# A change to a kernel

A Trainium2 kernel in raw Bass. Each change is traced through the code before it is run; then its result is given, and at the end why.

## The inputs

From the reference program:

~~~python
D_MODEL = 1024
BATCH = 1
SEQ = 512
DEPTH = 1
D_MIX = D_MODEL
D_A = D_MIX // 2
D_B = D_MIX - D_A
HEAD_A = 64
G_A = D_A // HEAD_A
HEAD_B = 64
H_B = D_B // HEAD_B
CHUNK = 128
DECAY_RANK = 64
ICLR_RANK = 64
LN_EPS = 1e-5
GN_EPS = 64e-5
ALPHA = (2 * DEPTH) ** 0.25
BETA = (8 * DEPTH) ** -0.25
N_COLS_A = 3 * D_A
N_COLS_B = 4 * D_B + DECAY_RANK + ICLR_RANK
N_COLS = N_COLS_A + N_COLS_B
DEPTH_2 = 2
N_MIXERS = 2
N_MLA = (DEPTH_2 + 1) // 2
N_HGRN = DEPTH_2 // 2
MLA_HEADS = 8
MLA_Q_LORA = 512
MLA_KV_LORA = 256
MLA_NOPE = 128
MLA_ROPE = 64
MLA_V = 128
ROPE_BASE = 10000.0
ATTN_BLOCK = 128
HGRN_HEADS = 8
HGRN_DK = D_MODEL // HGRN_HEADS
HGRN_DV = D_MODEL // HGRN_HEADS
HGRN_CHUNK = 32
D_FF = 4 * D_MODEL
EPS = 1e-6
_drawn_inputs = setup_inputs
def setup_inputs(seed=0):
    out = dict(first_inputs(seed))
    for name, value in second_inputs(seed + 1).items():
        if name != "x":
            out[name + "_2"] = value
    return out
def setup_inputs(seed=0):
    import zlib
    import numpy as np
    out = dict(_drawn_inputs(seed))
    spreads = {}
    factors = {'ln_v_g': 7.281,
     'ln_v_b': 28.845,
     'gn_g': 4.516,
     'gn_b': 3.895,
     'hgrn_lb_logits_2': 8.0,
     'b_spatial': 3.641}
    for name, (base, spread) in spreads.items():
        noise = np.random.default_rng([zlib.crc32(name.encode()), seed]).standard_normal(out[name].shape)
        drawn = base * np.exp(spread * noise) if base else spread * noise
        out[name] = __import__('jax').numpy.asarray(drawn.astype(out[name].dtype))
    for name, factor in factors.items():
        out[name] = (out[name] * factor).astype(out[name].dtype)
    return out
~~~

## The kernel

This version passes the check below. Parts that the changes do not touch are left out, as marked.

~~~python
from contextlib import ExitStack
import numpy as np
import concourse.bass as bass
from concourse import mybir
F32 = mybir.dt.float32
F32R = mybir.dt.float32r
I32 = mybir.dt.int32
ALU = mybir.AluOpType
ACT = mybir.ActivationFunctionType
AX = mybir.AxisListType.X
P = 128
def block_kernel(nc, x, c, w_ada, b_ada, w_in, mu_b, ln_v_g, ln_v_b, w_spatial, b_spatial, w0, w_up, a0, a_up,
# ... lines 13 to 18 left out
    DA = D // 2
    JA = DA // P
    HB = 64
    NH = DA // HB
    CH = 64
    NCH = T // CH
# ... lines 25 to 28 left out
    QL = mla_q_norm.shape[1] // P
    KVL = mla_kv_norm.shape[1] // P
# ... lines 31 to 36 left out
    with ctx:
# ... lines 38 to 40 left out
        def at(name, kb, shape, dt=F32):
            placed[name] = nc.alloc_sbuf_tensor_at(name, shape, dt, offset=base + int(kb * 1024))
            return placed[name]
        def sem(name):
            return ctx.enter_context(nc.semaphore(name))
# ... lines 46 to 62 left out
        MOD = at("mod", 140.25, [P, 24])
        SMALL = at("small", 140.375, [P, 96])
        CST = at("consts", 140.75, [P, 8])
# ... lines 66 to 81 left out
        RKVG = at("rkvg", 72, [P, 4 * JA, T])
# ... lines 83 to 86 left out
        ICL = at("iclr_a", 173, [P, JA, T])
        KKN = at("kk_norm", 181, [P, JA, T])
# ... lines 89 to 91 left out
        AR = [at(f"ar_ops{n}", 40 + 2 * n, [P, JA, 2 * CH]) for n in range(3)]
        BK = at("bk_ops", 46, [P, JA, 2 * CH])
# ... lines 94 to 106 left out
        SELT = at("head_spread", 201.5, [NH, JA, P])
        HST = at("head_stats", 203.5, [NH, T])
        ID2 = at("ident_halves", 114.75, [P, CH])
        EL = at("e_incl", 115, [P, JA, CH])
        ENL = at("e_neg", 116, [P, JA, CH])
        EX = at("e_excl", 117, [P, JA, CH])
# ... lines 113 to 125 left out
        CQ = at("latents", 141, [P, QL + KVL, T])
# ... lines 127 to 171 left out
        PB = [ctx.enter_context(nc.psum_tensor(f"bank{n}", [P, 512], F32)) for n in range(8)]
        rows, col_of = [], {}
        for name, src, n in (("gains", norm_gains.rearrange("l a (k p) -> (l a k) p", p=P), 8 * KT),
# ... lines 175 to 186 left out
                             ("q_norm", mla_q_norm.rearrange("l (k p) -> (l k) p", p=P), QL),
                             ("kv_norm", mla_kv_norm.rearrange("l (k p) -> (l k) p", p=P), KVL),
# ... lines 189 to 204 left out
        H0 = I0 + QL + KVL + 1
# ... lines 206 to 217 left out
        w_hi, w_lo = sem("w_hi"), sem("w_lo")
        job_done = sem("job_done")
# ... lines 220 to 226 stand in the diff
        v_turned = sem("v_turned")
        v_gelu, v_ms, v_sd, v_ready = sem("v_gelu"), sem("v_ms"), sem("v_sd"), sem("v_ready")
# ... lines 229 to 239 stand in the diff
                                                                                     "nd", "tok"))
# ... lines 241 to 254 stand in the diff
            sem("h_q"), sem("h_r"), sem("h_s"), sem("h_mx"), sem("h_exp"), sem("h_pn"), sem("h_pt"), sem("h_ptr"),
            sem("h_o"), sem("h_or"))
# ... lines 257 to 267 left out
        def mla_pipeline(engine, step):
            step(0, 0, None, None)
            with engine.Fori(0, HEADS // 2 - 1) as g:
                for s in range(2):
                    step(g * 2 + 1 + s, 1 - s, g * 2 + s, s)
            step(HEADS - 1, 1, HEADS - 2, 0, last=True)
            step(None, None, HEADS - 1, 1)
# ... lines 275 to 281 left out
        def following(k):
            return (k + 1) & (NCH - 1)
        def rwkv_pipeline(engine, step):
            step(0, 0, None, None, None, None)
            step(1, 1, 0, 0, None, None)
            with engine.Fori(0, (NCH - 2) // 3) as g:
                for n in range(3):
                    step(g * 3 + 2 + n, (2 + n) % 3, g * 3 + 1 + n, (1 + n) % 3, g * 3 + n, n)
            step(None, None, NCH - 1, (NCH - 1) % 3, NCH - 2, (NCH - 2) % 3)
            step(None, None, None, None, NCH - 1, (NCH - 1) % 3)
# ... lines 292 to 302 left out
        @block.sync
        def _(sp):
# ... lines 305 to 311 stand in the diff
                sp.dma_start(ADA[:, n % 2], ada_v[:, :, n * T:(n + 1) * T]).then_inc(ada_loaded[n % 2], 16)
            def load(c0, src, r=0, kt=8, m=P):
                if c0 >= 2:
                    sp.wait_ge(w_lo, c0 - 1 + r)
                sp.dma_start(WR[:, c0 % 2, 0:kt, 0:m], src).then_inc(w_loaded[c0 % 2], 16)
            with sp.Fori(1, (O0 - 1) // 2) as i:
                for s in range(2):
                    load(A0 + 2 + s, w_in_v[:, :, bass.ds(i * 2 * P + s * P, P)], (i - 1) * 2)
            load(O0 - 1, w_in_v[:, :, (O0 - 1) * P:O0 * P])
            with sp.Fori(0, KT // 2) as i:
                for s in range(2):
                    load(O0 + s, w_out_v[:, :, bass.ds(i * 2 * P + s * P, P)], i * 2)
            for j in range(QL + KVL):
                load(I0 + j, mla_in_v[:, :, j * P:(j + 1) * P])
            load(H0 - 1, mla_in_v[:, :, (QL + KVL) * P:(QL + KVL) * P + ROPE], m=ROPE)
            with sp.Fori(0, HEADS) as h:
                load(H0, uq_v[:, :, bass.ds(h * (NOPE + ROPE), NOPE)], h * 4, kt=QL)
                load(H0 + 1, uq_v[:, :, bass.ds(h * (NOPE + ROPE) + NOPE, ROPE)], h * 4, kt=QL, m=ROPE)
                load(H0 + 2, ukv_v[:, :, bass.ds(h * 2 * P, P)], h * 4, kt=KVL)
                load(H0 + 3, ukv_v[:, :, bass.ds(h * 2 * P + P, P)], h * 4, kt=KVL)
            with sp.Fori(0, KT // 2) as i:
                for s in range(2):
                    load(V0 + s, mla_o_v[:, :, bass.ds(i * 2 * P + s * P, P)], i * 2)
            def load_mlp(l, j0):
                with sp.Fori(0, NQ) as q:
                    with sp.Fori(0, KT // 2) as i:
                        for s in range(2):
                            load(j0 + s, w1_v[l][:, :, bass.ds(q * D + i * 2 * P + s * P, P)], q * 2 * KT + i * 2)
                    with sp.Fori(0, KT // 2) as i:
                        for s in range(2):
                            load(j0 + KT + s, w2_v[l][:, bass.ds(q * KT, KT), bass.ds(i * 2 * P + s * P, P)],
                                 q * 2 * KT + i * 2)
            load_mlp(0, F0)
            with sp.Fori(1, HEADS + 1) as h1:
                for j, part in enumerate((1, 0, 2, 3)):
                    load(G0 + j, hg_in_v[:, :, bass.ds(h1 * P + (part * D - P), P)], h1 * 4 - 4)
            with sp.Fori(0, KT // 2) as i:
                for s in range(2):
                    load(W0 + s, hg_o_v[:, :, bass.ds(i * 2 * P + s * P, P)], i * 2)
            load_mlp(1, E0)
            out_v = out[0].rearrange("(t p) d -> p t d", p=P)
            sp.wait_ge(out_h, TT)
            sp.dma_start(out_v[:, :, 0:T], OTOK[:, :, 0:T]).then_inc(stored, 16)
            sp.wait_ge(out_r, TT)
            sp.dma_start(out_v[:, :, T:2 * T], OTOK[:, :, T:2 * T]).then_inc(stored, 16)
            sp.wait_ge(stored, 32)
        @block.gpsimd
        def _(gp):
# ... lines 360 to 362 left out
            gp.memset(CST[:, 0:1], 1e-5)
            gp.memset(CST[:, 1:2], 1e-12)
            gp.memset(CST[:, 2:3], 64e-5)
            gp.memset(CST[:, 3:4], 1e-6)
            gp.memset(CST[:, 4:5], float(np.pi / 2))
# ... lines 368 to 399 left out
            gp.affine_select(out=WSP[:, :, :], in_=WSP[:, :, :], compare_op=ALU.is_ge, fill=0.0, base=0,
                             pattern=[[0, NH], [-1, P]], channel_multiplier=1).then_inc(wsp_masked, 1)
# ... lines 402 to 416 left out
            gp.memset(SELT[:, :, :], 1.0)
# ... lines 418 to 422 left out
            sel_f = SELT[:, :, :].rearrange("h j p -> h (j p)")
            gp.affine_select(out=sel_f, in_=sel_f, compare_op=ALU.is_ge, fill=0.0, base=0,
                             pattern=[[1, JA * P]], channel_multiplier=-HB)
# ... lines 426 to 432 stand in the diff
            gp.drain()
            for half in range(2):
# ... lines 435 to 440 left out
            for half in range(2):
# ... lines 442 to 447 left out
                gp.drain()
                gp.affine_select(out=md, in_=md, compare_op=ALU.is_ge, fill=0.0, base=15,
# ... lines 450 to 455 stand in the diff
            gp.memset(CMASK[:, :], 0.0)
            gp.drain()
            gp.affine_select(out=CMASK[:, :], in_=CMASK[:, :], compare_op=ALU.is_ge, fill=NEG, base=0,
                             pattern=[[-1, P]], channel_multiplier=1).then_inc(const_pool, 1)
            for j in range(QL + KVL):
# ... lines 461 to 464 left out
            with gp.Fori(0, HEADS) as h:
                low(H0, h * 4, kt=QL)
                low(H0 + 1, h * 4, kt=QL, m=ROPE)
                low(H0 + 2, h * 4, kt=KVL)
                low(H0 + 3, h * 4, kt=KVL)
# ... lines 470 to 509 left out
        def _(pe):
# ... lines 511 to 535 left out
            def modulation(n):
                pe.wait_ge(ada_part, n + 1)
# ... lines 538 to 591 left out
            for g in range(NH):
# ... lines 593 to 600 left out
            for j in range(JA):
                for t in range(TT):
                    for a in range(2):
                        g = 2 * j + a
                        mm = pe.matmul(PB[2 + j][a * HB:(a + 1) * HB, t * P:(t + 1) * P],
                                       VC[:, t * NH + g, :], WSPT[:, g, :], start=True, stop=True)
# ... lines 607 to 617 left out
            pe.wait_ge(kk_sq, 1)
            pe.wait_ge(lr_sig, 2)
            pe.wait_ge(sel_ready, 1)
            for j in range(JA):
                mm = pe.matmul(PB[6][0:NH, :], SEL[:, j, :], SQB[:, j, :], start=(j == 0), stop=(j == JA - 1))
            mm.then_inc(kk_ss, 1)
            pe.wait_ge(rk_ready, 1)
# ... lines 625 to 633 stand in the diff
            def hs(h, bank):
                return PB[bank][h % 2 * HB:h % 2 * HB + HB, h // 2 * HB:(h // 2 + 1) * HB]
# ... lines 636 to 639 left out
            def step(k1, s1, k2, s2, k3, s3):
                if k1 is not None:
                    hold((ch_ops, k1 + 1), (ch_vs, k1 + 1))
                    for j in range(JA):
                        pe.transpose(PB[6][:, j * P:(j + 1) * P], VS[:, j, :], IDENT[:, :])
                if k2 is not None:
                    hold((pw_dve, k2 * 4 + 3), (pw_act, k2 * 3 + 3))
                    each(0, X1T, TD).then_inc(pw_pe, 1)
                if k1 is not None:
                    for h, j, p in heads():
                        pe.matmul(PB[1 + h % 2][:, j * P:(j + 1) * P], BK[p:p + HB, j, :], AR[s1][p:p + HB, j, :],
                                  start=True, stop=True)
                    for h, j, p in heads():
                        mm = pe.matmul(hs(h, 3), AR[s1][p:p + HB, j, 0:CH], BK[p:p + HB, j, p:p + CH],
                                       start=True, stop=True)
                    mm.then_inc(ch_g, 1)
                    if k3 is not None:
                        hold((in_dve, k3 * 3 + 3))
                    for j in range(JA):
                        mm = pe.transpose(PB[5][:, j * P:(j + 1) * P], BK[:, j, :], IDENT[:, :])
                    mm.then_inc(ch_t, 1)
                if k2 is not None:
                    hold((pw_dve, k2 * 4 + 4))
                    each(0, NOT, TDF).then_inc(in_pe, 1)
                if k3 is not None:
                    hold((s_new, k3 + 1), (y_read, k3 + 1))
                    for h, j, p in heads():
                        mm = pe.matmul(hs(h, 4), AR[s3][p:p + HB, j, 0:CH], S[p:p + HB, j, :],
                                       start=True, stop=True)
                    mm.then_inc(z_done, 1)
                    for h, j, p in heads():
                        pe.matmul(PB[7][p:p + HB, j * HB:(j + 1) * HB], S[p:p + HB, j, :],
                                  AR[s3][p:p + HB, j, CH:P], start=(j == 0), stop=False)
# ... lines 673 to 677 left out
                if k2 is not None:
# ... lines 679 to 682 left out
                if k3 is not None:
                    hold((z_read, k3 + 1), (in_dve, k3 * 3 + 3))
                    each(4, TTM, ZS[s3]).then_inc(u_done, 1)
                if k1 is not None:
                    if k2 is not None:
                        hold((in_dve, k2 * 3 + 1))
                    for h, j, p in heads():
                        mm = pe.matmul(hs(h, 0), GA[CH - p:P - p, h, :], UV[s1][CH - p:P - p, h, :], start=True,
# ... lines 691 to 697 left out
                if k2 is not None:
                    hold((in_dve, k2 * 3 + 1), (in_act, k2 * 2 + 1))
# ... lines 700 to 703 left out
                if k3 is not None:
                    hold((u_read, k3 + 1))
                    for h, j, p in heads():
                        pe.matmul(PB[7][p:p + HB, (JA + j) * HB:(JA + j + 1) * HB], BKT[s3][:, j, p:p + HB],
                                  UV[s3][:, h, :], start=False, stop=False)
                    for h, j, p in heads():
                        mm = pe.matmul(PB[7][p:p + HB, j * HB:(j + 1) * HB], UV[s3][:, h, :], GR[s3][:, h, :],
# ... lines 711 to 716 left out
                if k2 is not None:
                    hold((in_dve, k2 * 3 + 2), (in_act, k2 * 2 + 2))
                    each(5, F2, Y1).then_inc(in_pe, 1)
            rwkv_pipeline(pe, step)
            pe.wait_ge(y_read, NCH + 1)
            for j in range(JA):
                mm = pe.matmul(PB[2 + j][:, :], BONES[:, :], YT[:, j, :], start=True, stop=True)
            mm.then_inc(gn_pe, 1)
            pe.wait_ge(gn_dve, 1)
# ... lines 726 to 734 stand in the diff
                        job(c0 + s, i * 2, fr, i * 2 + s + 1, hi=hi, lo=lo)
            two_jobs(O0, free["o"], "out")
# ... lines 737 to 749 left out
            two_jobs(I0, free["mi"], "mla")
            norm_sum()
            for j in range(2, QL + KVL):
                job(I0 + j, 0, free["mi"], j + 1)
            norm_sum()
            job(H0 - 1, 0, free["mi"], QL + KVL + 1, m=ROPE)
            norm_sum(SQK, 3)
            pe.wait_ge(const_pool, 2)
            def step(n, sn, o, so, last=False):
# ... lines 759 to 787 left out
                if n is not None:
                    job(H0, n * 4, h_q, n * 3 + 1, kt=QL, hi=CQH, lo=CQL, ready=(cq_lo, 0) if o is None else None)
# ... lines 790 to 796 left out
                if o is None:
                    pe.wait_ge(kr_ready, 1)
                if n is not None:
                    job(H0 + 1, n * 4, h_q, n * 3 + 1, kt=QL, m=ROPE, hi=CQH, lo=CQL)
# ... lines 801 to 805 left out
                if o is None:
                    pe.wait_ge(cq_lo, QL + KVL)
                if n is not None:
                    job(H0 + 2, n * 4, h_q, n * 3 + 2, kt=KVL, hi=CQH, lo=CQL, k0=QL)
# ... lines 810 to 925 left out
        def _(act):
# ... lines 927 to 943 left out
            for k in range(KT):
                act.activation(AH[:, k, :], XH[:, k, :], ACT.Identity, scale=MOD[:, KT + k:KT + k + 1],
                               bias=MOD[:, k:k + 1]).then_inc(act_hi, 1)
# ... lines 947 to 964 left out
            def shifted(i, s):
                high(B0 + 1 + s, i * 2)
                act.wait_ge(job_done, B0 + 1 + s + i * 2)
                act.wait_ge(p_free, i * 2 + s + 1)
                act.activation(PR[:, s, 1:T + 1], PB[(B0 + s) % 2][:, :], ACT.Copy).then_inc(p_copied, 1)
# ... lines 970 to 973 left out
            act.activation(SMALL[:, 64:96], SMALL[:, 32:64], ACT.Sqrt, scale=1.0 / HB, bias=CST[:, 0:1])\
# ... lines 975 to 979 left out
            high(O0)
# ... lines 981 to 987 stand in the diff
                act.activation(SIG[:, j, :], PB[(6 + j) % 8][:, :], ACT.Sigmoid, bias=col("w0", j))
            act.drain()
            act.sem_inc(lr_sig, 1)
            for j in range(JA):
                act.wait_ge(lr_done, JA + j + 1)
                act.activation(ICL[:, j, :], PB[2 + j][:, :], ACT.Sigmoid, bias=col("a0", j))
            act.drain()
# ... lines 995 to 1001 stand in the diff
            def prepare(k):
                t0 = bass.ds(k * CH, CH)
                act.activation(EL[:, :, :], CS[:, :, t0], ACT.Exp, scale=-KAPPA)
                act.activation(ENL[:, :, :], CS[:, :, t0], ACT.Exp, scale=KAPPA)
                act.activation(EX[:, :, :], SIG[:, :, t0], ACT.Exp, scale=-KAPPA)
                act.drain()
                act.sem_inc(ch_exp, 1)
            def values(k):
                for half in range(2):
                    act.activation(VS[:, :, half * CH:(half + 1) * CH],
                                   RKVG[:, 2 * JA:3 * JA, bass.ds(k * CH, CH)], ACT.Copy)
                act.drain()
                act.sem_inc(ch_vs, 1)
# ... lines 1015 to 1020 stand in the diff
                        rows_ = slice((1 - a) * CH, (2 - a) * CH)
                        act.activation(UV[s1][rows_, a::2, :],
                                       PB[6][rows_, :].rearrange("p (h d) -> p h d", d=HB)[:, a::2, :], ACT.Copy)
                    act.activation(BKT[s1][:, :, :].rearrange(flat), PB[5][:, :], ACT.Copy)
                    act.drain()
                    act.sem_inc(ch_tok, 1)
                    act.wait_ge(pw_pe, k1 * 4 + 1)
                    act.activation(X1T[:, :, :].rearrange(flat), PB[2][:, 0:JA * CH], ACT.Copy).then_inc(pw_act, 1)
                    values(following(k1))
                if k2 is not None:
                    act.wait_ge(in_pe, k2 * 4 + 2)
                    act.activation(FMT[:, :, :].rearrange(flat), PB[5][:, 0:JA * CH], ACT.Copy)
                    act.activation(TDT[:, :, :].rearrange(flat), PB[6][:, 0:JA * CH], ACT.Copy)
                    act.drain()
                    act.sem_inc(in_act, 1)
                if k1 is not None:
                    act.wait_ge(mv_done, k1 + 1)
                    act.activation(ZS[s1][:, :, :].rearrange(flat), PB[0][:, 0:JA * CH], ACT.Copy).then_inc(mv_read, 1)
                if k1 is not None:
                    act.wait_ge(pw_pe, k1 * 4 + 2)
                    act.activation(X1T[:, :, :].rearrange(flat), PB[2][:, 0:JA * CH], ACT.Copy).then_inc(pw_act, 1)
                if k2 is not None:
                    act.wait_ge(in_pe, k2 * 4 + 3)
                    act.activation(F2[:, :, :].rearrange(flat), PB[5][:, 0:JA * CH], ACT.Copy).then_inc(in_act, 1)
                if k3 is not None:
                    act.wait_ge(s_new, k3 + 2)
                    act.activation(YT[:, :, bass.ds(k3 * CH, CH)],
                                   PB[7][:, 0:JA * CH].rearrange("p (j t) -> p j t", j=JA), ACT.Copy)\
                        .then_inc(y_read, 1)
                if k1 is not None:
                    act.wait_ge(pw_pe, k1 * 4 + 3)
                    act.activation(X1T[:, :, :].rearrange(flat), PB[2][:, 0:JA * CH], ACT.Copy).then_inc(pw_act, 1)
            prepare(0)
            values(0)
# ... lines 1055 to 1063 stand in the diff
                src = U[:, k, :] if k < JA else CS[:, k - JA, :]
                act.activation(AH[:, k, :], src, ACT.Copy).then_inc(act_hi, 1)
# ... lines 1066 to 1078 left out
            act.activation(R2[:, :], PB[3][:, :], ACT.Sqrt, scale=1.0 / D, bias=CST[:, 0:1]).then_inc(ln_act, 1)
            norms, squares = [0], [0]
            def squares_of(src, n, ready, first):
                for k in range(n):
                    squares[0] += 1
                    if ready is not None:
                        act.wait_ge(ready, first + k)
                    act.wait_ge(nm_sq, squares[0])
                    act.activation(TMP[(squares[0] - 1) % 2][:, :], src[:, k, :], ACT.Square).then_inc(nm_act, 1)
            def deviation(n, eps=3, dst=R2, bank=2):
                norms[0] += 1
                act.wait_ge(nm_pe, norms[0])
                act.activation(dst[:, :], PB[bank][:, :], ACT.Sqrt, scale=1.0 / n, bias=CST[:, eps:eps + 1])\
# ... lines 1092 to 1104 left out
            deviation(D)
            act.wait_ge(rp_ang, 1)
# ... lines 1107 to 1118 stand in the diff
            for k in range(QL + KVL):
                if k == QL:
                    high(H0 + 1, kt=QL, m=ROPE)
                act.wait_ge(cq_hi, k + 1)
                g = col("q_norm", k) if k < QL else col("kv_norm", k - QL)
                act.activation(CQH[:, k, :], CQ[:, k, :], ACT.Copy, scale=g).then_inc(cqh_ready, 1)
            def step(n, sn, o, so, last=False):
                def exponentials(q):
                    w = (q + 1) * P
                    act.wait_ge(h_mx, o * TT + q + 1)
                    act.activation(PRB[q][:, 0:w], PB[SBANK[q]][:, 0:w], ACT.Exp, scale=SCALE,
                                   bias=SMALL[:, 8 + q:9 + q], accum_out=SMALL[:, 16 + q:17 + q])
                    act.drain()
                    act.sem_inc(h_exp, 1)
                def turned(q):
                    act.wait_ge(h_pt, o * TT + q + 1)
                    act.activation(PT[:, q % 2, 0:q + 1, :].rearrange("p b s -> p (b s)"),
                                   PB[4 + q % 2][:, 0:(q + 1) * P], ACT.Copy).then_inc(h_ptr, 1)
                if n is None:
                    high(V0 + 1)
                elif o is not None:
                    high(H0 + 1, n * 4, kt=QL, m=ROPE)
                if o is not None:
                    exponentials(0)
                    exponentials(1)
                    exponentials(2)
                if n is not None:
                    act.wait_ge(job_done, n * 4 + H0 + 1)
                    act.activation(QN[sn][:, :], PB[H0 % 2][:, :], ACT.Copy).then_inc(h_q, 1)
                    high(H0 + 2, n * 4, kt=KVL)
                if o is not None:
                    turned(0)
                    turned(1)
                    exponentials(3)
                if n is not None:
                    high(H0 + 3, n * 4, kt=KVL)
                if o is not None:
                    turned(2)
                if n is not None:
                    act.wait_ge(job_done, n * 4 + H0 + 3)
                    act.activation(KN[sn][:, :], PB[H0 % 2][:, :], ACT.Copy).then_inc(h_q, 1)
                    high(H0 + 4, n * 4, kt=KT if last else QL)
                if o is not None:
                    turned(3)
                if n is not None:
                    act.wait_ge(job_done, n * 4 + H0 + 4)
                    act.activation(VM[sn][:, :, :].rearrange("p t d -> p (t d)"), PB[(H0 + 1) % 2][:, :], ACT.Copy)\
                        .then_inc(h_q, 1)
                if o is not None:
                    act.wait_ge(h_o, o + 1)
                    act.activation(AH[:, bass.ds(o, 1), :], PB[6][:, :].rearrange("p (a t) -> p a t", a=1), ACT.Copy)\
                        .then_inc(act_hi, 1)
            mla_pipeline(act, step)
# ... lines 1172 to 1181 left out
            def mlp(l, j0, norm):
# ... lines 1183 to 1193 left out
                def hidden(q, i, s):
# ... lines 1195 to 1200 left out
                    act.activation(HH[:, bass.ds(i * 2 + s, 1), :],
# ... lines 1202 to 1228 left out
            def hgrn(n, o):
# ... lines 1230 to 1269 left out
                if o is not None:
                    act.wait_ge(g_ss, o + 1)
                    act.activation(OSD[:, :], PB[7][:, :], ACT.Sqrt, scale=1.0 / P, bias=CST[:, 3:4])\
# ... lines 1273 to 1278 left out
                if o is not None:
                    act.wait_ge(g_fin, o + 1)
                    act.activation(HH[:, bass.ds(o, 1), :], OG[:, :].rearrange("p (a t) -> p a t", a=1), ACT.Copy)\
# ... lines 1282 to 1298 left out
        def _(dve):
# ... lines 1300 to 1303 left out
            def tt(out_, a, b, op):
                return dve.tensor_tensor(out_, a, b, op)
            def stt(out_, a, sc, b, op0, op1):
                return dve.scalar_tensor_tensor(out=out_, in0=a, scalar=sc, in1=b, op0=op0, op1=op1)
            def after(signal, n=1):
                dve.drain()
                dve.sem_inc(signal, n)
            MUL, ADD, SUB = ALU.mult, ALU.add, ALU.subtract
            dve.wait_ge(c_ready, 1)
            def weigh(n):
# ... lines 1314 to 1316 left out
                for j in range(KT):
# ... lines 1318 to 1320 left out
                    else:
                        if j % 2 == 0:
# ... lines 1323 to 1329 stand in the diff
            dve.wait_ge(par_turned, 1)
            dve.tensor_copy(COL[:, 0:n_rows], PB[7][:, 0:n_rows])
# ... lines 1332 to 1351 left out
            after(p_free, 2)
# ... lines 1353 to 1379 left out
            after(wsp_r)
            def mix(s, dst, mu):
                tt(TMP[4 + s][:, :], PR[:, s, 0:T], PR[:, s, 1:T + 1], SUB)
                dve.drain()
# ... lines 1384 to 1390 stand in the diff
            dve.wait_ge(p_copied, 4 * JA + 1)
            mix(0, WAD[:, :], col("mu", 4 * JA))
# ... lines 1393 to 1403 left out
            R_, K_, V_, G_ = (RKVG[:, n * JA:(n + 1) * JA, :] for n in range(4))
            for j in range(JA):
                dve.tensor_scalar(KKN[:, j, :], K_[:, j, :], col("k_k", j), None, MUL)
            dve.drain()
            tt(SQB[:, :, :], KKN[:, :, :], KKN[:, :, :], MUL).then_inc(kk_sq, 1)
# ... lines 1409 to 1414 left out
            for j in range(JA):
                t = TMP[4 + j % 2]
                dve.tensor_scalar(t[:, :], ICL[:, j, :], 1.0, col("k_a", j), SUB, MUL)
                dve.drain()
                stt(K_[:, j, :], t[:, :], 1.0, K_[:, j, :], ADD, MUL)
            dve.drain()
            dve.wait_ge(kk_ss, 1)
# ... lines 1422 to 1438 stand in the diff
            dve.wait_ge(const_pool, 1)
            dve.drain()
# ... lines 1441 to 1453 stand in the diff
                tt(dst[:, :, :].rearrange(flat), PB[bank][:, 0:JA * CH], plus[:, :, :].rearrange(flat), ADD)\
                    .then_inc(signal, 1)
            def step(k1, s1, k2, s2, k3, s3):
                if k2 is not None:
                    dve.wait_ge(pw_pe, k2 * 4 + 4)
                    added(TDF, 0, TD, pw_dve)
                    dve.drain()
                if k1 is not None:
# ... lines 1462 to 1472 left out
                    for a in range(2):
                        g = PB[1 + a][:, :].rearrange("p (h s) -> p h s", s=P)
                        tt(GR[s1][:, a::2, :], g[:, :, CH:P], bc1(MSKG[:, CH:P], JA), MUL)
                    after(ch_nd)
                if k2 is not None:
                    dve.wait_ge(in_pe, k2 * 4 + 1)
                    copied(FM, 0, in_dve)
                if k3 is not None:
                    dve.wait_ge(mv_read, k3 + 1)
                    dve.wait_ge(z_done, k3 + 1)
                    added(ZS[s3], 4, ZS[s3], z_read)
# ... lines 1484 to 1486 left out
                if k3 is not None:
                    dve.wait_ge(u_done, k3 + 1)
                    for a in range(2):
                        half = slice(a * CH, (a + 1) * CH)
                        dve.tensor_copy(UV[s3][half, a::2, :],
# ... lines 1492 to 1500 stand in the diff
                    for a in range(2):
                        half = slice(a * CH, (a + 1) * CH)
                        tt(NOT[half, :, :], GA[half, a::2, :], NDT[half, :, :], SUB)
                if k2 is not None:
                    dve.wait_ge(in_pe, k2 * 4 + 3)
                    added(Y1, 0, TDT, in_dve)
                if k3 is not None:
                    dve.wait_ge(y_done, k3 + 1)
                    sv = S[:, :, :].rearrange("p j i -> p (j i)")
                    tt(sv, PB[7][:, JA * CH:], sv, ADD)
                    dve.drain()
# ... lines 1512 to 1519 stand in the diff
                if k2 is not None:
                    dve.drain()
# ... lines 1522 to 1540 stand in the diff
                tt(AL[:, k, :], src, AH[:, k, :].bitcast(F32), SUB).then_inc(act_lo, 1)
            dve.sem_inc(free["o"], 2)
# ... lines 1543 to 1549 stand in the diff
                dve.drain()
                tt(KKN[:, j, :], KKN[:, j, :], BON[:, j, :], ADD)
# ... lines 1552 to 1554 left out
                tt(CS[:, j, :], KKN[:, j, :], G_[:, j, :], MUL)
                after(ob_ready)
            low_out(2 * JA - 1)
            for k in range(KT):
                dve.wait_ge(job_done, O0 + k + 1)
                stt(M[:, k, :], PB[(O0 + k) % 2][:, :], MOD[:, 2 * KT + k:2 * KT + k + 1], XH[:, k, :], MUL, ADD)\
# ... lines 1561 to 1566 left out
            after(ln_dve)
# ... lines 1568 to 1574 left out
            dve.sem_inc(free["mi"], 2)
# ... lines 1576 to 1592 left out
            def add_to_residual(layer, which):
                inverse(R2)
                residual_tiles(R2, lambda k: stt(XH[:, k, :], M[:, k, :], gain(layer, which, k), XH[:, k, :], MUL,
# ... lines 1596 to 1609 left out
            for part in (hi1, hi2, float(2 * np.pi - hi1 - hi2)):
                stt(ANG[:, :], SIN[:, :], -part, ANG[:, :], MUL, ADD)
                dve.drain()
            dve.tensor_scalar(ANG[:, :], ANG[:, :], -3.1415925, 3.1415925, ALU.max, ALU.min)
            after(rp_ang)
# ... lines 1615 to 1624 left out
            def latent_square(k):
                squares[0] += 1
                dve.wait_ge(nm_act, squares[0])
                t, total = TMP[(squares[0] - 1) % 2], (SQA if k < QL else SQK)
                if k in (0, QL):
# ... lines 1630 to 1633 left out
                if k in (QL - 1, QL + KVL - 1):
                    dve.sem_inc(nm_dve, 1)
            for k in range(QL + KVL):
                if k == 3:
# ... lines 1638 to 1645 left out
                    after(rp_ang)
                dve.wait_ge(job_done, I0 + k + 1)
# ... lines 1648 to 1654 stand in the diff
            dve.tensor_scalar(SIN[ROPE // 2:ROPE, :], SIN[ROPE // 2:ROPE, :], -1.0, None, MUL)
            dve.wait_ge(rp_sin, 2)
            def latents(k0, n, norm, r):
                for k in range(n + 1):
                    if k < n:
                        tt(CQ[:, k0 + k, :], CQ[:, k0 + k, :], r[:, :], MUL)
                        after(cq_hi)
                    if k:
                        dve.wait_ge(cqh_ready, k0 + k)
                        stt(CQL[:, k0 + k - 1, :], CQ[:, k0 + k - 1, :], col(norm, k - 1),
                            CQH[:, k0 + k - 1, :].bitcast(F32), MUL, SUB).then_inc(cq_lo, 1)
            inverse(TMP[3])
            latents(0, QL, "q_norm", TMP[3])
# ... lines 1668 to 1671 left out
            after(kr_ready)
            inverse(R3, R3)
            latents(QL, KVL, "kv_norm", R3)
            dve.sem_inc(h_or, 1)
            dve.wait_ge(const_pool, 2)
            def step(n, sn, o, so, last=False):
                def row_max(q):
                    w = (q + 1) * P
                    ps = PB[SBANK[q]]
                    dve.wait_ge(h_s, o * TT + q + 1)
                    tt(ps[:, q * P:w], ps[:, q * P:w], CMASK[:, :], ADD)
                    dve.drain()
                    dve.tensor_reduce(SMALL[:, q:q + 1], ps[:, 0:w], AX, ALU.max)
                    dve.drain()
                    dve.tensor_scalar(SMALL[:, 8 + q:9 + q], SMALL[:, q:q + 1], -SCALE, None, MUL).then_inc(h_mx, 1)
                def normalise(q):
                    w = (q + 1) * P
                    dve.wait_ge(h_exp, o * TT + q + 1)
                    dve.reciprocal(SMALL[:, 24 + q:25 + q], SMALL[:, 16 + q:17 + q])
                    dve.drain()
                    dve.tensor_scalar(PRB[q][:, 0:w], PRB[q][:, 0:w], SMALL[:, 24 + q:25 + q], None, MUL)\
                        .then_inc(h_pn, 1)
                if o is not None:
                    row_max(0)
                    row_max(1)
                    normalise(0)
                    row_max(2)
                    normalise(1)
                    row_max(3)
                    normalise(2)
                    normalise(3)
                if n is not None:
                    dve.wait_ge(job_done, n * 4 + H0 + 2)
                    rope(QR[sn][:, :], PB[(H0 + 1) % 2][0:ROPE, :], TMP[4], TMP[5])
                    after(h_r)
                if o is not None:
                    dve.wait_ge(act_hi, o + 8 * USE["mla_o"] + 1)
                    tt(AL[:, bass.ds(o, 1), :], PB[6][:, :].rearrange("p (a t) -> p a t", a=1),
                       AH[:, bass.ds(o, 1), :].bitcast(F32), SUB)
                    dve.drain()
                    dve.sem_inc(act_lo, 1)
                    dve.sem_inc(h_or, 1)
            dve.sem_inc(free["mo"], 2)
            mla_pipeline(dve, step)
# ... lines 1716 to 1744 left out
            def mlp(l, j0):
# ... lines 1746 to 1748 left out
                def up(q):
                    with dve.Fori(0, KT // 2) as i:
                        for s in range(2):
# ... lines 1752 to 1756 left out
                            tt(HL[:, bass.ds(i * 2 + s, 1), :], TMP[4 + s][:, :].rearrange("p (a t) -> p a t", a=1),
                               HH[:, bass.ds(i * 2 + s, 1), :].bitcast(F32), SUB).then_inc(m_hidlo, 1)
# ... lines 1759 to 1811 left out
            def hgrn(n, o):
# ... lines 1813 to 1829 left out
                if o is not None:
                    dve.wait_ge(g_inc, o + 1)
                    for k in range(T // HC - 1):
# ... lines 1833 to 1835 left out
                        else:
                            stt(ST[:, k + 1, :], ST[:, k, :], EBL[:, k:k + 1], ps, MUL, ADD).then_inc(g_st, 1)
# ... lines 1838 to 1863 left out
                if o is not None:
                    dve.wait_ge(act_hi, o + 8 * USE["hgrn_o"] + 1)
                    tt(HL[:, bass.ds(o, 1), :], OG[:, :].rearrange("p (a t) -> p a t", a=1),
                       HH[:, bass.ds(o, 1), :].bitcast(F32), SUB).then_inc(act_lo, 1)
# ... lines 1868 to 1898 left out
~~~

## The check

Each version is built for the chip and then run in the instruction-level simulator with its race detector on. The run must end, and the outputs must be finite and agree with the reference within bounds. A version can fail by a data race, a semaphore race, a deadlock, NaN or inf, wrong values, a read of memory that it has not written, or a refusal by the build. The simulator fills memory that was never written with NaN and refuses most reads of bytes that still belong to an earlier tile.

## Change 1, to the kernel above

~~~diff
--- before.py
+++ after.py
@@ -220,7 +220,7 @@
         act_hi, act_lo = sem("act_hi"), sem("act_lo")
         const_ready, const_pool = sem("const_ready"), sem("const_pool")
         x_turned, x_read, par_turned = sem("x_turned"), sem("x_read"), sem("par_turned")
-        ada_used, ada_part = sem("ada_used"), sem("ada_part")
+        ada_part = sem("ada_part")
         c_ready, ada_done, mod_ready = sem("c_ready"), sem("ada_done"), sem("mod_ready")
         gate_ready = sem("gate_ready")
         free = {n: sem("free_" + n) for n in ("a", "b", "o", "mi", "h", "mo", "f0", "g", "go", "f1")}
@@ -229,11 +229,11 @@
         wsp_t, wsp_r, sp_done, u_ready, oa_ready = (sem("wsp_t"), sem("wsp_r"), sem("sp_done"), sem("u_ready"),
                                                     sem("oa_ready"))
         wsp_masked = sem("wsp_masked")
-        p_copied, p_free, p_mixed = sem("p_copied"), sem("p_free"), sem("p_mixed")
+        p_copied, p_free = sem("p_copied"), sem("p_free")
         lr_tanh, lr_done, lr_sig = sem("lr_tanh"), sem("lr_done"), sem("lr_sig")
-        sel_ready, kk_rs, kk_sp, gn_rs, gn_sp = (sem(n) for n in ("sel_ready", "kk_rs", "kk_sp", "gn_rs", "gn_sp"))
+        sel_ready, hs_sd, hs_rs, hs_sp = (sem(n) for n in ("sel_ready", "head_sd", "head_rstd", "head_spread_done"))
         decay_ready = sem("decay_ready")
-        kk_sq, kk_ss, kk_sd, rk_ready, rk_done, bulk_ready = (sem("kk_sq"), sem("kk_ss"), sem("kk_sd"),
+        kk_sq, kk_ss, rk_ready, rk_done, bulk_ready = (sem("kk_sq"), sem("kk_ss"),
                                                               sem("rk_ready"), sem("rk_done"), sem("bulk_ready"))
         g_silu = sem("g_silu")
         ch_exp, ch_vs, ch_ops, ch_g, ch_t, ch_nd, ch_tok = (sem("ch_" + n) for n in ("exp", "vs", "ops", "g", "t",
@@ -241,14 +241,15 @@
         pw_pe, pw_dve, pw_act, in_pe, in_dve, in_act = (sem(n) for n in ("pw_pe", "pw_dve", "pw_act", "in_pe",
                                                                          "in_dve", "in_act"))
         mv_done, mv_read = sem("mv_done"), sem("mv_read")
+        ch_fs = sem("ch_fs")
         z_done, z_read, u_done, u_read, s_new, y_done, y_read = (
             sem("z_done"), sem("z_read"), sem("u_done"), sem("u_read"), sem("s_new"), sem("y_done"), sem("y_read"))
-        gn_pe, gn_dve, gn_act, ob_ready = sem("gn_pe"), sem("gn_dve"), sem("gn_act"), sem("ob_ready")
+        gn_pe, gn_dve, ob_ready = sem("gn_pe"), sem("gn_dve"), sem("ob_ready")
         ln_sq, ln_sub = sem("ln_sq"), sem("ln_sub")
         ln_pe, ln_dve, ln_act = sem("ln_pe"), sem("ln_dve"), sem("ln_act")
         nm_dve, nm_pe, nm_act, nm_sq = sem("nm_dve"), sem("nm_pe"), sem("nm_act"), sem("nm_sq")
         rp_ang, rp_sin = sem("rp_ang"), sem("rp_sin")
-        cq_ready, kr_ready = sem("cq_ready"), sem("kr_ready")
+        kr_ready = sem("kr_ready")
         cq_hi, cqh_ready, cq_lo = sem("cq_normed"), sem("cq_high"), sem("cq_low")
         lb_diff, lb_exp = sem("lb_diff"), sem("lb_exp")
         h_q, h_r, h_s, h_mx, h_exp, h_pn, h_pt, h_ptr, h_o, h_or = (
@@ -305,7 +306,7 @@
             sp.dma_start(CSIL[:, 0:KT], c.rearrange("a (p j) -> (a p) j", j=KT)).then_inc(c_loaded, 16)
             for n in range(6):
                 if n >= 2:
-                    sp.wait_ge(ada_used, n - 1)
+                    sp.wait_ge(ada_part, n - 1)
                 if n == 4:
                     for j in range(2):
                         sp.dma_start(WR[:, j, :, :], w_in_v[:, :, j * P:(j + 1) * P]).then_inc(w_loaded[j], 16)
@@ -426,7 +427,7 @@
             gp.drain()
             gp.affine_select(out=sel_f, in_=sel_f, compare_op=ALU.is_gt, fill=0.0, base=HB,
                              pattern=[[-1, JA * P]], channel_multiplier=HB).then_inc(sel_ready, 1)
-            gp.wait_ge(p_mixed, 4 * JA + 1)
+            gp.wait_ge(p_free, 2 + 4 * JA + 1)
             gp.memset(MSKG[:, :], 1.0)
             gp.memset(MSKS[:, :], 1.0)
             gp.memset(MSKD[:, :], 0.0)
@@ -450,6 +451,29 @@
                                  pattern=[[16, CH // 16], [0, 16]], channel_multiplier=-1)
                 gp.drain()
             gp.tensor_tensor(MSKSD[:, :], MSKS[:, :], MSKD[:, :], ALU.mult).then_inc(const_pool, 1)
+            def operands(k, slot):
+                t0 = bass.ds(k * CH, CH)
+                r_, k_ = RKVG[:, 0:JA, :], RKVG[:, JA:2 * JA, :]
+                gp.tensor_tensor(AR[slot][:, :, 0:CH], KKN[:, :, t0], EX[:, :, :], ALU.mult)
+                gp.tensor_tensor(AR[slot][:, :, CH:P], r_[:, :, t0], EL[:, :, :], ALU.mult)
+                for p in (0, CH):
+                    gp.drain()
+                    gp.tensor_tensor(BK[p:p + CH, :, p:p + CH], ICL[p:p + CH, :, t0], ENL[p:p + CH, :, :], ALU.mult)
+                    gp.tensor_tensor(BK[p:p + CH, :, CH - p:P - p], k_[p:p + CH, :, t0], ENL[p:p + CH, :, :],
+                                     ALU.mult)
+                gp.drain()
+                gp.sem_inc(ch_ops, 1)
+            def step(k1, s1, k2, s2, k3, s3):
+                if k1 is not None:
+                    gp.wait_ge(ch_t, k1 + 1)
+                    gp.wait_ge(ch_exp, k1 + 2)
+                    if k3 is not None:
+                        gp.wait_ge(u_done, k3 + 1)
+                    operands(following(k1), (s1 + 1) % 3)
+            gp.wait_ge(bulk_ready, 1)
+            gp.wait_ge(ch_exp, 1)
+            operands(0, 0)
+            rwkv_pipeline(gp, step)
             with gp.Fori(0, KT // 2) as i:
                 for s in range(2):
                     low(O0 + s, i * 2)
@@ -625,9 +649,9 @@
             for j in range(JA):
                 mm = pe.matmul(PB[2 + j][:, :], BONES[:, :], SQB[:, j, :], start=True, stop=True)
             mm.then_inc(rk_done, 1)
-            pe.wait_ge(kk_rs, 1)
-            for j in range(JA):
-                pe.matmul(PB[(6 + j) % 8][:, :], SELT[:, j, :], HST[:, :], start=True, stop=True).then_inc(kk_sp, 1)
+            pe.wait_ge(hs_rs, 1)
+            for j in range(JA):
+                pe.matmul(PB[(6 + j) % 8][:, :], SELT[:, j, :], HST[:, :], start=True, stop=True).then_inc(hs_sp, 1)
             pe.wait_ge(bulk_ready, 1)
             def heads():
                 return [(h, h // 2, (h % 2) * HB) for h in range(NH)]
@@ -726,9 +750,9 @@
             for j in range(JA):
                 mm = pe.matmul(PB[6][0:NH, :], SEL[:, j, :], SQB[:, j, :], start=(j == 0), stop=(j == JA - 1))
             mm.then_inc(gn_pe, 1)
-            pe.wait_ge(gn_rs, 1)
-            for j in range(JA):
-                pe.matmul(PB[2 + j][:, :], SELT[:, j, :], HST[:, :], start=True, stop=True).then_inc(gn_sp, 1)
+            pe.wait_ge(hs_rs, 2)
+            for j in range(JA):
+                pe.matmul(PB[2 + j][:, :], SELT[:, j, :], HST[:, :], start=True, stop=True).then_inc(hs_sp, 1)
             def six_jobs(c0, fr, hi=AH, lo=AL):
                 with pe.Fori(1, KT // 2) as i:
                     for s in range(2):
@@ -981,7 +1005,7 @@
             act.wait_ge(job_done, O0)
             act.wait_ge(p_free, 4 * JA + 1)
             act.activation(PR[:, 0, 1:T + 1], PB[(O0 - 1) % 2][:, :], ACT.Copy).then_inc(p_copied, 1)
-            act.wait_ge(p_mixed, 4 * JA + 1)
+            act.wait_ge(p_free, 2 + 4 * JA + 1)
             act.activation(WAD[0:64, :], WAD[0:64, :], ACT.Tanh).then_inc(lr_tanh, 1)
             for j in range(JA):
                 act.wait_ge(lr_done, j + 1)
@@ -995,7 +1019,7 @@
             act.sem_inc(lr_sig, 1)
             act.activation(RKVG[:, 3 * JA:4 * JA, :], RKVG[:, 3 * JA:4 * JA, :], ACT.Silu).then_inc(g_silu, 1)
             act.wait_ge(kk_ss, 1)
-            act.activation(HST[:, :], PB[6][0:NH, :], ACT.Sqrt, bias=CST[0:NH, 1:2]).then_inc(kk_sd, 1)
+            act.activation(HST[:, :], PB[6][0:NH, :], ACT.Sqrt, bias=CST[0:NH, 1:2]).then_inc(hs_sd, 1)
             act.wait_ge(decay_ready, 1)
             act.sem_inc(y_read, 1)
             flat = "p h s -> p (h s)"
@@ -1015,6 +1039,7 @@
             def step(k1, s1, k2, s2, k3, s3):
                 if k1 is not None:
                     act.wait_ge(ch_ops, k1 + 1)
+                    act.wait_ge(ch_fs, k1 + 1)
                     prepare(following(k1))
                     act.wait_ge(ch_t, k1 + 1)
                     for a in range(2):
@@ -1055,9 +1080,9 @@
             rwkv_pipeline(act, step)
             act.wait_ge(gn_pe, 2)
             act.activation(HST[:, :], PB[6][0:NH, :], ACT.Sqrt, scale=1.0 / HB, bias=CST[0:NH, 2:3])\
-                .then_inc(gn_act, 1)
+                .then_inc(hs_sd, 1)
             high(O0 + 1)
-            act.wait_ge(gn_rs, 1)
+            act.wait_ge(hs_rs, 2)
             for k in range(KT):
                 if k >= JA:
                     act.wait_ge(ob_ready, k - JA + 1)
@@ -1107,12 +1132,12 @@
             act.activation(SIN[:, :], ANG[:, :], ACT.Sin).then_inc(rp_sin, 1)
             for j in range(1, QL + KVL):
                 high(I0 + j + 1)
-                squares_of(CQ[:, j - 1:j, :], 1, cq_ready, j)
+                squares_of(CQ[:, j - 1:j, :], 1, free["mi"], 2 + j)
                 if j == 4:
                     act.wait_ge(rp_ang, 2)
                     act.activation(COS[:, :], ANG[:, :], ACT.Sin).then_inc(rp_sin, 1)
             high(H0, kt=QL)
-            squares_of(CQ[:, QL + KVL - 1:QL + KVL, :], 1, cq_ready, QL + KVL)
+            squares_of(CQ[:, QL + KVL - 1:QL + KVL, :], 1, free["mi"], 2 + QL + KVL)
             deviation(QL * P)
             deviation(KVL * P, dst=R3, bank=3)
             act.sem_inc(h_q, 1)
@@ -1323,7 +1348,6 @@
                             dve.drain()
                         stt(acc[:, :], w, cj, acc[:, :], MUL, ADD)
                 dve.drain()
-                dve.sem_inc(ada_used, 1)
                 dve.sem_inc(ada_part, 1)
             weigh(0)
             weigh(1)
@@ -1384,7 +1408,6 @@
                 stt(dst, TMP[4 + s][:, :], mu, PR[:, s, 1:T + 1], MUL, ADD)
                 dve.drain()
                 dve.sem_inc(p_free, 1)
-                dve.sem_inc(p_mixed, 1)
             for i in range(4 * JA):
                 dve.wait_ge(p_copied, i + 1)
                 mix(i % 2, RKVG[:, i, :], col("mu", i))
@@ -1422,17 +1445,17 @@
             for j in range(JA):
                 stt(SQB[:, j, :], R_[:, j, :], col("r_k", j), K_[:, j, :], MUL, MUL)
             after(rk_ready)
-            dve.wait_ge(kk_sd, 1)
+            dve.wait_ge(hs_sd, 1)
             dve.reciprocal(HST[:, :], HST[:, :])
-            after(kk_rs)
+            after(hs_rs)
             dve.wait_ge(rk_done, 1)
             for j in range(JA):
                 tt(BON[:, j, :], PB[2 + j][:, :], V_[:, j, :], MUL)
             for j in range(JA):
-                dve.wait_ge(kk_sp, j + 1)
-                tt(KKN[:, j, :], KKN[:, j, :], PB[(6 + j) % 8][:, :], MUL)
-            dve.drain()
-            tt(ICL[:, :, :], KKN[:, :, :], ICL[:, :, :], MUL)
+                dve.wait_ge(hs_sp, j + 1)
+                stt(KKN[:, j, :], KKN[:, j, :], -1.0, PB[(6 + j) % 8][:, :], MUL, MUL)
+            dve.drain()
+            stt(ICL[:, :, :], KKN[:, :, :], -1.0, ICL[:, :, :], MUL, MUL)
             dve.memset(S[:, :, :], 0.0)
             tt(ID2[:, :], IDENT[:, 0:CH], IDENT[:, CH:P], ADD)
             dve.wait_ge(g_silu, 1)
@@ -1441,13 +1464,6 @@
             dve.sem_inc(bulk_ready, 1)
             dve.sem_inc(s_new, 1)
             flat = "p h s -> p (h s)"
-            def operands(k, slot):
-                t0 = bass.ds(k * CH, CH)
-                stt(AR[slot][:, :, 0:CH], KKN[:, :, t0], -1.0, EX[:, :, :], MUL, MUL)
-                tt(AR[slot][:, :, CH:P], R_[:, :, t0], EL[:, :, :], MUL)
-                for p in (0, CH):
-                    tt(BK[p:p + CH, :, p:p + CH], ICL[p:p + CH, :, t0], ENL[p:p + CH, :, :], MUL)
-                    tt(BK[p:p + CH, :, CH - p:P - p], K_[p:p + CH, :, t0], ENL[p:p + CH, :, :], MUL)
             def copied(dst, bank, signal):
                 dve.tensor_copy(dst[:, :, :].rearrange(flat), PB[bank][:, 0:JA * CH]).then_inc(signal, 1)
             def added(dst, bank, plus, signal):
@@ -1492,9 +1508,6 @@
                                         PB[4][half, 0:JA * CH].rearrange("p (j d) -> p j d", d=HB))
                     after(u_read)
                 if k1 is not None:
-                    dve.wait_ge(ch_exp, k1 + 2)
-                    operands(following(k1), (s1 + 1) % 3)
-                if k1 is not None:
                     dve.wait_ge(pw_pe, k1 * 4 + 2)
                     dve.tensor_copy(X1[:, :, :].rearrange(flat), PB[1][:, 0:JA * CH])
                     added(TD, 3, TD, pw_dve)
@@ -1512,8 +1525,9 @@
                     tt(S[:, :, :], S[:, :, :], bc(FS[:, s3, :], CH), MUL)
                     after(s_new)
                 if k1 is not None:
+                    dve.wait_ge(ch_exp, k1 + 2)
                     dve.tensor_copy(FS[:, (s1 + 1) % 3, :], EL[:, :, CH - 1])
-                    after(ch_ops)
+                    after(ch_fs)
                 if k1 is not None:
                     dve.wait_ge(pw_pe, k1 * 4 + 3)
                     added(TD, 3, TD, pw_dve)
@@ -1522,19 +1536,19 @@
                     dve.wait_ge(in_pe, k2 * 4 + 4)
                     added(TTM, 5, Y1, in_dve)
             dve.wait_ge(ch_exp, 1)
-            operands(0, 0)
             dve.tensor_copy(FS[:, 0, :], EL[:, :, CH - 1])
-            after(ch_ops)
+            after(ch_fs)
             rwkv_pipeline(dve, step)
             dve.wait_ge(gn_pe, 1)
             for j in range(JA):
                 stt(YT[:, j, :], PB[2 + j][:, :], -1.0 / HB, YT[:, j, :], MUL, ADD)
             dve.drain()
+            dve.wait_ge(ch_ops, NCH + 1)
             tt(SQB[:, :, :], YT[:, :, :], YT[:, :, :], MUL)
             after(gn_dve)
-            dve.wait_ge(gn_act, 1)
+            dve.wait_ge(hs_sd, 2)
             dve.reciprocal(HST[:, :], HST[:, :])
-            after(gn_rs)
+            after(hs_rs)
             def low_out(k):
                 src = U[:, k, :] if k < JA else CS[:, k - JA, :]
                 dve.wait_ge(act_hi, 8 * USE["out"] + k + 1)
@@ -1543,7 +1557,7 @@
             for k in range(JA):
                 low_out(k)
             for j in range(JA):
-                dve.wait_ge(gn_sp, j + 1)
+                dve.wait_ge(hs_sp, JA + j + 1)
                 tt(KKN[:, j, :], YT[:, j, :], PB[2 + j][:, :], MUL)
                 dve.drain()
                 dve.tensor_scalar(KKN[:, j, :], KKN[:, j, :], col("gn_g", j), col("gn_b", j), MUL, ADD)
@@ -1648,7 +1662,6 @@
                 tt(CQ[:, k, :], PB[(I0 + k) % 2][:, :], R1[:, :], MUL)
                 dve.drain()
                 dve.sem_inc(free["mi"], 1)
-                dve.sem_inc(cq_ready, 1)
                 if k:
                     latent_square(k - 1)
             latent_square(QL + KVL - 1)
~~~

### Trace

1. The hunks, in the diff's order.
 - Semaphores: `ada_used`, `p_mixed`, `kk_sd`, `gn_act`, `kk_rs`, `gn_rs`, `kk_sp`, `gn_sp` and `cq_ready` go; `hs_sd`, `hs_rs`, `hs_sp` and `ch_fs` are new.
 - SP waits on `ada_part`.
 - GpSimd waits on `p_free`, gains `operands` and runs `rwkv_pipeline` before `low(O0 ...)`.
 - PE waits on `hs_rs` 1 and 2, and counts both spreads on `hs_sp`.
 - ACT waits on `p_free`, raises `hs_sd`, adds a `ch_fs` wait, waits on `hs_rs` 2, and gates the latent squares with `free["mi"]`.
 - DVE drops the old counters, stores KKN negated, loses `operands`, keeps the FS copy under `ch_fs`, waits for `ch_ops` NCH+1 before SQB, and waits for `hs_sp` at JA+j+1.

2. `ada_part` for `ada_used`: `weigh` drained and then incremented both, side by side. Load n=2 waits for 1, n=5 for 4. The value sequence is identical, so ADA[n%2] is free at the same point.

3. `p_free` for `p_mixed`: `after(p_free, 2)` starts it at 2, and each `mix` adds 1 after a drain. There are 4*JA+1 mixes, the last into WAD. With JA=4 the wait is for 2+16+1=19, reached only after the WAD mix. All increments are DVE's, so `act.activation(WAD[0:64...` and the mask memsets start no sooner than before.

4. `free["mi"]` for `cq_ready`: `dve.sem_inc(free["mi"], 2)`, then +1 per latent tile after a drain. Tile k finishes at 3+k. ACT reads tile j-1 at 2+j = 3+(j-1), and the last tile, 5, at 2+6=8. The two counts agree.

5. Shared head semaphores. `hs_sd`: ACT raises 1 after the first Sqrt and 2 after the second, which waits for `gn_pe` 2. `hs_rs`: DVE raises 1, then 2 after `hs_sd` 2. `hs_sp`: PE adds 4 for the first spread, 4 for the second, and DVE waits for 1..4, then 5..8. Could ACT overwrite HST while PE still reads it? The first spread precedes `gn_pe` in PE order, and matmuls complete in program order by the Trainium skill's TensorE page. Each count has one incrementing engine; no wait can be met by a foreign increment.

6. Signs. KKN becomes -kk·rstd through `stt(KKN, -1.0, PB)`, with one PSUM tensor input, which is legal. A drain follows, then ICL = -1·KKN·ICL = kk·iclr, as before. AR's first half was -KKN·EX and is now KKN·EX with the negated KKN, the same value. KKN is overwritten from YT at the output stage, so no later line sees the changed sign.

7. Legality on GpSimd: AR, BK, KKN, ICL, RKVG, EL, ENL and EX are all `at(...)` SBUF tensors, float32 in the printed ones; EX's is printed too. No operand is in PSUM. BK's halves start at partitions 0 and 64, with inputs on the same partitions. The p=0 and p=64 writes fill columns 0:64 and 64:128 of each half, so all of BK is written.

8. First inputs. GpSimd waits for `bulk_ready` 1 and `ch_exp` 1. DVE raises `bulk_ready` after KKN, K_, ICL, the `const_pool` wait and a drain. ACT raises `ch_exp` after a drain behind EL, ENL, EX. The old DVE `operands(0, 0)` followed the same two points, so earlier owners of AR and BK at 40 to 48 KiB are ordered as well. GpSimd raises `const_pool` before it waits for `bulk_ready`; no cycle.

9. Pipeline, with T=512, CH=64, NCH=8.
 - k1=0: GpSimd waits for `ch_t` 1 and `ch_exp` 2, then writes AR[1] and BK, and `ch_ops` becomes 2.
 - k1=1: AR[2].
 - k1=2, k3=0: `u_done` 1, then AR[0].
 - k1=7, s1=1, k3=5: `following` gives chunk 0, `u_done` 6, AR[2]; `ch_ops` ends at 9.

10. Is AR[s3] still being read when rewritten? Printed PE reads of AR[s3] are the z matmuls into bank 4 and the first PB[7] group, both before `each(4, TTM, ZS[s3]).then_inc(u_done, 1)`. In-order completion makes `u_done` k3+1 cover both. BK's reads are the two product groups and the transposes, and the last transpose raises `ch_t`. GpSimd holds for both.

11. Are EL, ENL or EX overwritten early? `prepare(following(k1))` now waits for `ch_ops` k1+1 (GpSimd's reads drained) and `ch_fs` k1+1 (DVE's copy drained). Both readers are covered. FS[(s1+1)%3] is also FS[s3]: its read is in the S multiply, and `after(s_new)` drains before the copy overwrites it.

12. The earlier `ch_ops` also told PE that DVE was well through step k1-1; now it does not. Which banks lose cover?
 - PB[6], written first: ACT's UV read precedes `values`, hence `ch_vs`; the TDT read is under `in_act` k2*2+1, which PE held in the previous step.
 - PB[0], PB[1], PB[2], PB[3]: the product groups follow `hold((pw_dve, k2*4+3), (pw_act, k2*3+3))`. On DVE that lies after the X1 copy, the GR products, Y1 and the TD additions; on ACT after the ZS and X1T copies.
 - PB[5]: `in_dve` k3*3+3 is held before the BK transpose.
 - PB[4], PB[7]: `s_new`, `y_read` are held.
 With k2 None only k1=0 is concerned, where nothing earlier is in flight in the pipeline.

13. ACT keeps that implied order through `ch_fs` k1+1. UV[s1] and BKT[s1] last served chunk k1-3, whose PE reads are in step k1-1, before `ch_t` k1+1. ZS[s1] is behind `mv_done`, later still. TDT is rewritten after `in_pe` of the new step, past PE's hold on `in_dve` k2*3+2 for the old Y1. These are covered by data waits.

14. Deadlock? DVE's FS copy needs `ch_exp` k1+2; ACT gives it after `ch_ops` and `ch_fs` k1+1, both from the previous trip. GpSimd's `u_done` k3+1 needs z and earlier DVE counts, none behind `ch_ops` k1+2. `low(O0...)` waits behind GpSimd's pipeline, but PE's O0 job and ACT's `high(O0 + 1)` also follow theirs, and nothing inside the pipeline reads those weights. The waits form no loop.

15. The tail: the redundant `operands(0)` still reads KKN and writes AR[2] and BK. DVE holds for `ch_ops` 9 before SQB; `gn_dve`, the second sum, ACT's HST and AH writes, and DVE's KKN rewrite all descend from it. Only the YT update precedes it, and YT is no operand of GpSimd.

16. Weighing: no fault has been found. The riskiest new accesses are GpSimd's AR slot rewrite beside PE, closed by `gp.wait_ge(u_done, k3 + 1)`, and the last stray operands, closed by `dve.wait_ge(ch_ops, NCH + 1)`. What remains open is overlap in unprinted placements and lines. The forecast is a pass.

Verdict before the run: it passes the check (chance of passing: 88 in 100).

### Result

The version passed the check. It also gave the right result on a Trainium2 chip.

## Why change 1 passed

A near version failed with a data race:

~~~text
RaceCondition: Serialization hazard (Pool instruction with Q7 core 4 reading SBUF partitions 64-79 then Pool instruction with Q7 core 0 reading SBUF partitions 64-79): the earlier instruction is Pool instruction #114 and engine Pool is only synchronized with Pool instructions through #112 when the current instruction issues; two Q7 cores both reading, or both writing, the same 16 SBUF partitions at the same time can corrupt data and hang the Pool engine (seen on trn2 hardware). Make the Pool engine wait for the earlier instruction's completion before it issues the current one.
Earlier instruction:
[cut]
~~~

From that version to this one:

~~~diff
--- before.py
+++ after.py
@@ -458,4 +458,5 @@
                 gp.tensor_tensor(AR[slot][:, :, CH:P], r_[:, :, t0], EL[:, :, :], ALU.mult)
                 for p in (0, CH):
+                    gp.drain()
                     gp.tensor_tensor(BK[p:p + CH, :, p:p + CH], ICL[p:p + CH, :, t0], ENL[p:p + CH, :, :], ALU.mult)
                     gp.tensor_tensor(BK[p:p + CH, :, CH - p:P - p], k_[p:p + CH, :, t0], ENL[p:p + CH, :, :],
@@ -1543,4 +1544,5 @@
                 stt(YT[:, j, :], PB[2 + j][:, :], -1.0 / HB, YT[:, j, :], MUL, ADD)
             dve.drain()
+            dve.wait_ge(ch_ops, NCH + 1)
             tt(SQB[:, :, :], YT[:, :, :], YT[:, :, :], MUL)
             after(gn_dve)
~~~

The weakest point is the mapping of Q7 cores inside `operands`. Both AR products start at partition 0, so core 4 handles partitions 64 to 79. On the trip `p = CH`, the BK products start at partition 64, and cores are counted from the operand's start, so core 0 handles the same 64 to 79. The Trainium skill's GPSIMD page says consecutive Pool instructions are not a barrier between cores; the message supplies the stricter rule that two cores both reading one group of 16 partitions is itself a hazard.

`gp.drain()` as the first line of `for p in (0, CH):` runs on that trip between the AR products and the BK products at 64, so the earlier reads are finished. The drain that closes `operands`, before `gp.sem_inc(ch_ops, 1)`, does the same before the next call's full-width products.

The near version lacks the loop drain and also `dve.wait_ge(ch_ops, NCH + 1)`; the latter holds DVE, not Pool, so it does not bear on this message. Its message names core 4, then core 0, both reading 64-79, with Pool synchronized only through #112 and the earlier instruction #114. Likely #114 is an AR product and the later one a BK product at start 64; the message names no tensor. The drain of the trip `p = 0` also stands between this pair, so by the code either drain alone separates it; no version with only one of the two was run. The passing version also gave the right result on a chip.

The trace in hindsight. The forecast was right. Steps 9 to 11 decided it on ordering between engines: slots 0, 1 and 2, `ch_ops` ending at 9, and the `u_done`, `ch_t` and `ch_fs` waits all recount. The trace missed the hazard inside the Pool engine, however: step 7 notes "BK's halves start at partitions 0 and 64" but stops at operand legality and never asks which core reads those partitions, and the loop's `gp.drain()` is never discussed. Steps 10 and 12 lean on PE and DVE sequences with lines left out, and step 16 leaves overlap in unprinted placements open; the passing run settles those doubts for the simulator, and the correct chip result agrees.

To carry over. When elementwise work moves to GpSimd, list the start partition of each consecutive instruction, and where it changes over shared partitions, check for a drain or completion wait between them, even when both only read.
